# S5 mixer: state-to-output matmuls on block-diagonal state tiles, with new PSUM banks for y and the conv LayerNorm statistics

A Trainium2 kernel in raw Bass, reviewed for correctness before it was run.

## The reference

~~~python
import math
import jax, jax.numpy as jnp
from jax import lax
import numpy as np
D_MODEL = 1024
BATCH = 1
SEQ = 512
DEPTH = 1
CHUNK = 64
D_MIX = D_MODEL
D_SSM = D_MIX // 2
SSM_GROUP = 16
N_SSM_GROUPS = D_SSM // SSM_GROUP
SSM_STATE = 64
D_CONV = D_MIX - D_SSM
CONV_WIDTH = 31
D_IN_PROJ = D_SSM + 2 * D_CONV
PEER_HEADS = 8
PEER_KEYS = 128
PEER_EXPERTS = PEER_KEYS * PEER_KEYS
PEER_TOPK = 16
PEER_DKEY = 256
PEER_HALF = PEER_DKEY // 2
PEER_BLOCK = 128
EPS = 1e-6
DT_MIN = 0.001
DT_MAX = 0.1
kernel_name = "hybrid_s5_conformer_peer_block"
def rmsnorm(x, g):
    xf = x.astype(jnp.float32)
    out = xf * lax.rsqrt(jnp.mean(xf * xf, axis=-1, keepdims=True) + EPS) * g.astype(jnp.float32)
    return out.astype(x.dtype)
def s5_mixer(u, lam_re, lam_im, log_dt, b_re, b_im, c_re, c_im, d_skip, glu_w, glu_b):
    bsz, seq, _ = u.shape
    f32 = jnp.float32
    ug = u.astype(f32).reshape(bsz, seq, N_SSM_GROUPS, SSM_GROUP)
    lr = lam_re.astype(f32)
    li = lam_im.astype(f32)
    dt = jnp.exp(log_dt.astype(f32))[:, None]
    mag = jnp.exp(lr * dt)
    ang = li * dt
    lb_re = mag * jnp.cos(ang)
    lb_im = mag * jnp.sin(ang)
    num_re = lb_re - 1.0
    num_im = lb_im
    den = lr * lr + li * li
    f_re = (num_re * lr + num_im * li) / den
    f_im = (num_im * lr - num_re * li) / den
    br = b_re.astype(f32)
    bi = b_im.astype(f32)
    bb_re = f_re[..., None] * br - f_im[..., None] * bi
    bb_im = f_re[..., None] * bi + f_im[..., None] * br
    bu_re = jnp.einsum('blgh,gph->blgp', ug, bb_re)
    bu_im = jnp.einsum('blgh,gph->blgp', ug, bb_im)
    a_re = jnp.broadcast_to(lb_re[None, None], (1, seq, N_SSM_GROUPS, SSM_STATE))
    a_im = jnp.broadcast_to(lb_im[None, None], (1, seq, N_SSM_GROUPS, SSM_STATE))
    def combine(e1, e2):
        a1r, a1i, b1r, b1i = e1
        a2r, a2i, b2r, b2i = e2
        return (a1r * a2r - a1i * a2i,
                a1r * a2i + a1i * a2r,
                a2r * b1r - a2i * b1i + b2r,
                a2r * b1i + a2i * b1r + b2i)
    _, _, s_re, s_im = lax.associative_scan(combine, (a_re, a_im, bu_re, bu_im), axis=1)
    y = (jnp.einsum('blgp,ghp->blgh', s_re, c_re.astype(f32))
         - jnp.einsum('blgp,ghp->blgh', s_im, c_im.astype(f32))
         + d_skip.astype(f32).reshape(N_SSM_GROUPS, SSM_GROUP) * ug)
    y = jax.nn.gelu(y, approximate=False)
    gate = jnp.einsum('blgh,ghk->blgk', y, glu_w.astype(f32)) + glu_b.astype(f32).reshape(N_SSM_GROUPS, SSM_GROUP)
    y = y * jax.nn.sigmoid(gate)
    return y.reshape(bsz, seq, D_SSM).astype(u.dtype)
def conformer_conv(v, g, conv_w, conv_b, ln_g, ln_b):
    h = v * jax.nn.sigmoid(g)
    h = lax.conv_general_dilated(
        h, conv_w[:, None, :], window_strides=(1,), padding=[(CONV_WIDTH - 1, 0)],
        dimension_numbers=('NWC', 'WIO', 'NWC'), feature_group_count=D_CONV) + conv_b
    hf = h.astype(jnp.float32)
    mu = jnp.mean(hf, axis=-1, keepdims=True)
    var = jnp.mean(jnp.square(hf - mu), axis=-1, keepdims=True)
    hn = (hf - mu) * lax.rsqrt(var + EPS) * ln_g.astype(jnp.float32) + ln_b.astype(jnp.float32)
    return jax.nn.silu(hn).astype(v.dtype)
def peer_ffn(xn, w_q, sub_k1, sub_k2, u_tab, v_tab):
    bsz, seq, d = xn.shape
    xt = xn.reshape(-1, PEER_BLOCK, d)
    k1 = sub_k1.astype(jnp.float32)
    k2 = sub_k2.astype(jnp.float32)
    def block(xb):
        q = (xb @ w_q).astype(jnp.float32).reshape(PEER_BLOCK, PEER_HEADS, 2, PEER_HALF)
        s1 = jnp.einsum('thk,nk->thn', q[:, :, 0], k1)
        s2 = jnp.einsum('thk,nk->thn', q[:, :, 1], k2)
        v1, i1 = lax.top_k(s1, PEER_TOPK)
        v2, i2 = lax.top_k(s2, PEER_TOPK)
        cand = (v1[..., :, None] + v2[..., None, :]).reshape(PEER_BLOCK, PEER_HEADS, PEER_TOPK * PEER_TOPK)
        sc, ci = lax.top_k(cand, PEER_TOPK)
        e1 = jnp.take_along_axis(i1, ci // PEER_TOPK, axis=-1)
        e2 = jnp.take_along_axis(i2, ci % PEER_TOPK, axis=-1)
        eid = e1 * PEER_KEYS + e2
        gates = jax.nn.softmax(sc, axis=-1)
        u_sel = u_tab[eid]
        act = jax.nn.gelu(jnp.einsum('td,thkd->thk', xb, u_sel).astype(jnp.float32), approximate=False)
        w = (gates * act).astype(xb.dtype)
        return jnp.einsum('thk,thkd->td', w, v_tab[eid])
    out = lax.map(block, xt)
    return out.reshape(bsz, seq, d)
def setup_inputs(seed: int = 0) -> dict:
    key = jax.random.key(seed)
    ks = jax.random.split(key, 24)
    f32 = jnp.float32
    nrm = lambda k, shape, s: (jax.random.normal(k, shape, f32) * s).astype(f32)
    L_, G, P, H = DEPTH, N_SSM_GROUPS, SSM_STATE, SSM_GROUP
    x = jax.random.normal(ks[0], (BATCH, SEQ, D_MODEL), f32)
    norm1_g = 1.0 + nrm(ks[1], (L_, D_MODEL), 0.02)
    w_in = nrm(ks[2], (L_, D_MODEL, D_IN_PROJ), D_MODEL ** -0.5)
    lam_re = -0.5 + nrm(ks[3], (L_, G, P), 0.01)
    lam_im = math.pi * jnp.arange(P, dtype=f32)[None, None, :] + nrm(ks[4], (L_, G, P), 0.01)
    log_dt = jax.random.uniform(ks[5], (L_, G), f32, math.log(DT_MIN), math.log(DT_MAX))
    ssm_b_re = nrm(ks[6], (L_, G, P, H), (2.0 * H) ** -0.5)
    ssm_b_im = nrm(ks[7], (L_, G, P, H), (2.0 * H) ** -0.5)
    ssm_c_re = nrm(ks[8], (L_, G, H, P), (2.0 * P) ** -0.5)
    ssm_c_im = nrm(ks[9], (L_, G, H, P), (2.0 * P) ** -0.5)
    ssm_d = nrm(ks[10], (L_, D_SSM), 1.0)
    glu_w = nrm(ks[11], (L_, G, H, H), H ** -0.5)
    glu_b = nrm(ks[12], (L_, D_SSM), 0.02)
    conv_w = nrm(ks[13], (L_, CONV_WIDTH, D_CONV), CONV_WIDTH ** -0.5)
    conv_b = nrm(ks[14], (L_, D_CONV), 0.02)
    conv_ln_g = 1.0 + nrm(ks[15], (L_, D_CONV), 0.02)
    conv_ln_b = nrm(ks[16], (L_, D_CONV), 0.02)
    w_out = nrm(ks[17], (L_, D_MIX, D_MODEL), D_MIX ** -0.5)
    norm2_g = 1.0 + nrm(ks[18], (L_, D_MODEL), 0.02)
    peer_wq = nrm(ks[19], (L_, D_MODEL, PEER_HEADS * PEER_DKEY), D_MODEL ** -0.5)
    peer_k1 = nrm(ks[20], (L_, PEER_KEYS, PEER_HALF), PEER_HALF ** -0.5)
    peer_k2 = nrm(ks[21], (L_, PEER_KEYS, PEER_HALF), PEER_HALF ** -0.5)
    peer_u = nrm(ks[22], (L_, PEER_EXPERTS, D_MODEL), D_MODEL ** -0.5)
    kv, kf = jax.random.split(ks[23])
    peer_v = nrm(kv, (L_, PEER_EXPERTS, D_MODEL), 0.5)
    final_g = 1.0 + nrm(kf, (D_MODEL,), 0.02)
    return {"x": x, "norm1_g": norm1_g, "w_in": w_in, "lam_re": lam_re, "lam_im": lam_im,
            "log_dt": log_dt, "ssm_b_re": ssm_b_re, "ssm_b_im": ssm_b_im, "ssm_c_re": ssm_c_re,
            "ssm_c_im": ssm_c_im, "ssm_d": ssm_d, "glu_w": glu_w, "glu_b": glu_b,
            "conv_w": conv_w, "conv_b": conv_b, "conv_ln_g": conv_ln_g, "conv_ln_b": conv_ln_b,
            "w_out": w_out, "norm2_g": norm2_g, "peer_wq": peer_wq, "peer_k1": peer_k1,
            "peer_k2": peer_k2, "peer_u": peer_u, "peer_v": peer_v, "final_g": final_g}
def reference(x, norm1_g, w_in, lam_re, lam_im, log_dt, ssm_b_re, ssm_b_im, ssm_c_re, ssm_c_im,
              ssm_d, glu_w, glu_b, conv_w, conv_b, conv_ln_g, conv_ln_b, w_out, norm2_g,
              peer_wq, peer_k1, peer_k2, peer_u, peer_v, final_g):
    for l in range(DEPTH):
        h = rmsnorm(x, norm1_g[l])
        z = h @ w_in[l]
        u_ssm = z[..., :D_SSM]
        v_conv = z[..., D_SSM:D_SSM + D_CONV]
        g_conv = z[..., D_SSM + D_CONV:]
        y_ssm = s5_mixer(u_ssm, lam_re[l], lam_im[l], log_dt[l], ssm_b_re[l], ssm_b_im[l],
                         ssm_c_re[l], ssm_c_im[l], ssm_d[l], glu_w[l], glu_b[l])
        y_conv = conformer_conv(v_conv, g_conv, conv_w[l], conv_b[l], conv_ln_g[l], conv_ln_b[l])
        x = x + jnp.concatenate([y_ssm, y_conv], axis=-1) @ w_out[l]
        x = x + peer_ffn(rmsnorm(x, norm2_g[l]), peer_wq[l], peer_k1[l], peer_k2[l], peer_u[l], peer_v[l])
    return rmsnorm(x, final_g)
_drawn_inputs = setup_inputs
def setup_inputs(seed=0):
    import zlib
    import numpy as np
    out = dict(_drawn_inputs(seed))
    spreads = {}
    factors = {'lam_re': 200.0,
     'glu_b': 5.871,
     'final_g': 21.493,
     'lam_im': 16.087,
     'log_dt': 15.995,
     'ssm_b_re': 22.163,
     'ssm_b_im': 21.469,
     'ssm_c_re': 22.646,
     'ssm_c_im': 24.207}
    for name, (base, spread) in spreads.items():
        noise = np.random.default_rng([zlib.crc32(name.encode()), seed]).standard_normal(out[name].shape)
        drawn = base * np.exp(spread * noise) if base else spread * noise
        out[name] = __import__('jax').numpy.asarray(drawn.astype(out[name].dtype))
    for name, factor in factors.items():
        out[name] = (out[name] * factor).astype(out[name].dtype)
    return out
~~~

## The kernel before

This version passed the check below.

Parts that the change does not touch are left out, as marked.

~~~python
from contextlib import ExitStack
import numpy as np
import concourse.bass as bass
from concourse import mybir
F32 = mybir.dt.float32
F32R = mybir.dt.float32r
F16 = mybir.dt.float16
U32 = mybir.dt.uint32
ALU = mybir.AluOpType
ACT = mybir.ActivationFunctionType
AX_X = mybir.AxisListType.X
P = 128
D = 1024
T = 512
NC = D // P
GROUPS, CH, STATE = 32, 16, 64
PAIRS = GROUPS // 2
SUB = P // CH
NSUB = T // SUB
CT = 4
GPT = GROUPS // CT
WIDTH = 31
DCT = 3
GP_TAP = 21
PAD = WIDTH - 1
HEADS, KEYS, TOPK = 8, 128, 16
TB = T // P
EPS = 1e-6
WIN, WOUT, WQ = 0, 12, 20
UT = WQ + 2 * HEADS
VT = UT + KEYS
NTILES = VT + KEYS
ALONE = 32
STEP_TOK = 8
SPREAD = T // STEP_TOK
GROUP = 4
GCH = 64
PIECES = 4
OH = 4
GSCALE = 16384.0
GLU_AT = 3
SCAN_AT = 13
EXP_AT = 18
V_G1, V_G2, V_GF, V_CB, V_LG, V_LB, V_D, V_GB, V_CW = 0, 8, 16, 24, 28, 32, 36, 40, 44
NV = V_CW + CT * WIDTH
S_LR, S_LI, S_DT, S_BR, S_BI, S_CR, S_CI = 0, 16, 32, 48, 304, 560, 816
NS = 1072
NEG = -3.0e38
TWO_PI = (6.28125, 0.0019350051879882812, 3.019916050e-07)
MAGIC = 12582912.0
PI_IN = 3.1415925
def wait(eng, sem, value):
    if not (isinstance(value, int) and value <= 0):
        eng.wait_ge(sem, value)
class Chain:
    def __init__(self, eng, sem):
        self.eng, self.sem, self.n = eng, sem, 0
    def step(self, ins):
        ins.then_inc(self.sem, 1)
        self.n += 1
        self.eng.wait_ge(self.sem, self.n)
def build(nc, vecs, ssm, xT, glu_bd, keys, tiles, outT):
    with ExitStack() as ctx:
        def sb(name, shape, dt=F32, c=ctx):
            return c.enter_context(nc.sbuf_tensor(name, shape, dt))
        def sem(name):
            return ctx.enter_context(nc.semaphore(name))
# ... lines 68 to 82 left out
        PS = ctx.enter_context(nc.psum_tensor("PS", [P, 8, T], F32))
        u_scr = nc.dram_tensor("u_scr", [SUB, CH, GROUPS, NSUB], F32).ap()
        y_scr = nc.dram_tensor("y_scr", [SUB, CH, GROUPS, NSUB], F32).ap()
        act_scr = nc.dram_tensor("act_scr", [KEYS, P, T], F32).ap()
        gate_scr = nc.dram_tensor("gate_scr", [P, T // GCH, KEYS * GCH], F32).ap()
        pre = ExitStack()
        prm = sb("prm", [P, NS], F32, pre)
        bd = sb("bd", [P, CT, P], F32, pre)
        xuc = sb("xuc", [P, NC, T], F32, pre)
        hc = sb("hc", [P, CT, PAD + T], F32, pre)
        sg = sb("sg", [P, 2, T], F32, pre)
        names = ("kk", "exps", "phi", "turns", "red", "half", "mag", "sin", "sinh", "cos", "pr", "pi",
                 "fpr", "fpi", "nfpr", "nfpi", "t9")
        tab = {n: sb("tab_" + n, [P, PAIRS, SUB + 1], F32, pre) for n in names}
        rev_r = sb("rev_r", [P, PAIRS, SUB], F32, pre)
        rev_i = sb("rev_i", [P, PAIRS, SUB], F32, pre)
        small = sb("small", [P, 12, PAIRS], F32, pre)
        cp_r = sb("cp_r", [P, PAIRS, SUB + 1, CH], F32, pre)
        cp_i = sb("cp_i", [P, PAIRS, SUB + 1, CH], F32, pre)
        m1 = sb("m1", [P, 2, PAIRS, P], F32, pre)
        rot_r = sb("rot_r", [P, PAIRS, NSUB + 1], F32, pre)
        rot_i = sb("rot_i", [P, PAIRS, NSUB + 1], F32, pre)
        big = sb("big", [P, 8320], F32, pre)
        prod = sb("prod", [P, 2, T], F32, pre)
        pre.close()
        u_t = xuc[:, 0:CT, :]
        cv = xuc[:, CT:NC, :]
        gp_taps = [(DCT, k) for k in range(WIDTH)] + [(DCT - 1, k) for k in range(GP_TAP, WIDTH)]
        gp_sum = {DCT: cv[:, DCT, :], DCT - 1: sg[:, 0, :]}
        m2 = x2[:].rearrange("p c t -> p (c t)").rearrange("p (g m) -> p g m", g=GROUPS)
        tmp = big[:, 0:PAIRS * (SUB + 1) * CH]
        kimp = big[:, 0:4096].rearrange("p (g m) -> p g m", g=GROUPS)
        za, zb, zc, zt = (big[:, i * 1024:(i + 1) * 1024] for i in range(4))
        ysb = big[:, 0:2048]
        sq = big[:, 4096:8192].rearrange("p (c t) -> p c t", c=NC)
        ab_r = big[:, 4096:6144].rearrange("p (a j h) -> p a j h", a=PAIRS, j=SUB)
        ab_i = big[:, 6144:8192].rearrange("p (a j h) -> p a j h", a=PAIRS, j=SUB)
        u_sub = big[:, 4096:6144].rearrange("p (g c) -> p g c", g=GROUPS)
        sp_r = big[:, 6144:7184].rearrange("p (a c) -> p a c", a=PAIRS)
        sp_i = big[:, 7184:8224].rearrange("p (a c) -> p a c", a=PAIRS)
        y_t = big[:, 4096:6144].rearrange("p (a t) -> p a t", a=CT)
        peer = ExitStack()
        act_sb = sb("act_sb", [P, 2, T], F32, peer)
        q_sb = sb("q_sb", [P, 2, T], F32, peer)
        oh_1 = sb("oh_1", [P, OH, GROUP, KEYS], F16, peer)
        oh_gh = sb("oh_gh", [P, OH, GROUP, KEYS], F16, peer)
        oh_gl = sb("oh_gl", [P, OH, GROUP, KEYS], F16, peer)
        iota_h = sb("iota_h", [P, KEYS], F16, peer)
        e1T = sb("e1T", [P, P], F32, peer)
        e2T = sb("e2T", [P, P], F32, peer)
        gT = sb("gT", [P, P], F32, peer)
        ghT = sb("ghT", [P, P], F16, peer)
        ghTf = sb("ghTf", [P, P], F32, peer)
        glT = sb("glT", [P, P], F32, peer)
        topv = sb("topv", [P, 2, TB, TOPK], F32, peer)
# ... lines 138 to 181 left out
            "sq_done", "ms_done", "std_done", "rhs_hi_done", "rhs_done"))
        dt_done, angle_done, trig_done, tab_done, ab_done, cp_done = map(sem, (
            "dt_done", "angle_done", "trig_done", "tab_done", "ab_done", "cp_done"))
        m1_part, m1_out, k_part, k_out, m2_zero, m2_in = map(sem, (
            "m1_part", "m1_out", "k_part", "k_out", "m2_zero", "m2_in"))
        u_stored, u_in, z_done, z_read, sp_done, m2_used, y_done, y_out, y_stored, y_in = map(sem, (
            "u_stored", "u_in", "z_done", "z_read", "sp_done", "m2_used", "y_done", "y_out", "y_stored", "y_in"))
        ypre_done, gelu_done, glu_done, gsig_done, yssm_done = map(sem, (
            "ypre_done", "gelu_done", "glu_done", "gsig_done", "yssm_done"))
        tap_done = [sem(f"tap_done{a}") for a in range(DCT)]
        h_ready, pool_chain, sig_done, prod_done, prod_used, cv3_done = map(sem, (
            "h_ready", "pool_chain", "sig_done", "prod_done", "prod_used", "cv3_done"))
        mean_done, xc_done, csq_done, var_done, cstd_done, hn_done, silu_done = map(
            sem, ("mean_done", "xc_done", "csq_done", "var_done",
                  "cstd_done", "hn_done", "silu_done"))
        half_done, x2_done = sem("half_done"), sem("x2_done")
        sq2_done, ms2_done, std2_done, xn_done, xhi_done, xn_ready = map(sem, (
            "sq2_done", "ms2_done", "std2_done", "xn_done", "xhi_done", "xn_ready"))
        s_done, s_out, top_done, key_done, sub_done, exp_done, sel_done, selT_done, selT_out, wt_part = map(sem, (
            "s_done", "s_out", "top_done", "key_done", "sub_done", "exp_done", "sel_done", "selT_done", "selT_out",
            "wt_part"))
        oh_done = [sem(f"oh_done{s}") for s in range(OH)]
        g_mm = [sem(f"g_mm{s}") for s in range(OH)]
        g_out = [sem(f"g_out{s}") for s in range(OH)]
        g_stored = [sem(f"g_stored{s}") for s in range(2)]
        ga_in = [sem(f"ga_in{s}") for s in range(2)]
        wt_done = [sem(f"wt_done{s}") for s in range(2)]
        peer_done, fin_done, fsq_done, fms_done, fstd_done, out_ready, out_stored = map(sem, (
            "peer_done", "fin_done", "fsq_done", "fms_done", "fstd_done", "out_ready", "out_stored"))
        block = ctx.enter_context(nc.Block())
        TURN_TILES = SPREAD // TB
        TILE_GROUPS = STEP_TOK // GROUP
        SLOT_USES = P // GROUP // OH
        R_WOUT, R_WQ, R_U, R_V = WOUT // 2, WQ // 2, UT // 2, VT // 2
        R_SPREAD = R_U + ALONE // 2
        R_REST = R_SPREAD + SPREAD // 2
        @block.sync
        def _(sp):
# ... lines 220 to 245 left out
            sp.wait_ge(m1_part, 8)
            sp.dma_start(u_sub, u_scr.rearrange("j h g c -> (j h) g c")).then_inc(u_in, 16)
            sp.wait_ge(m2_zero, 1)
            sp.wait_ge(k_out, 8)
            for j in range(SUB):
                n = (SUB - j) * CH
                sp.dma_start(m2[j * CH:(j + 1) * CH, :, j * CH:P], kimp[0:CH, :, 0:n]).then_inc(m2_in, 16)
            load(R_WOUT + 1, 0)
            load(R_WOUT + 1, 1)
            sp.wait_ge(m2_used, 1)
            sp.dma_start(x2[:], xT).then_inc(x_again, 16)
            sp.wait_ge(y_out, 4)
            sp.dma_start(y_scr.rearrange("i h g c -> (i h) (g c)"), ysb).then_inc(y_stored, 16)
            sp.wait_ge(y_stored, 16)
            for q in range(GPT):
# ... lines 261 to 338 left out
        def _(pool):
            def split_lo(r, s):
                pool.wait_ge(hi_done[s], r + 1)
                pool.tensor_tensor(w_lo[:, s, :], raw[:, s, :], w_hi[:, s, :].bitcast(F32), ALU.subtract
                                   ).then_inc(lo_done[s], 1)
# ... lines 344 to 351 left out
            pool.iota(tab["kk"][:], [[0, PAIRS], [1, SUB + 1]], base=0, channel_multiplier=0,
                      allow_small_or_imprecise_dtypes=True).then_inc(iota_ok, 1)
            pool.memset(ones[:], 1.0).then_inc(const_ok, 1)
            pool.memset(epsc[:], EPS).then_inc(const_ok, 1)
            pool.memset(ident[:], 0.0).then_inc(const_ok, 1)
            pool.wait_ge(const_ok, 3)
            pool.affine_select(out=ident[:], in_=ident[:], compare_op=ALU.not_equal, fill=1.0, base=0,
                               pattern=[[-1, P]], channel_multiplier=1).then_inc(const_ok, 1)
            pool.memset(hc[:, :, 0:PAD], 0.0).then_inc(const_ok, 1)
            pool.iota(iota_row[:], [[1, P]], base=0, channel_multiplier=0,
                      allow_small_or_imprecise_dtypes=True).then_inc(const_ok, 1)
            pool.iota(iota16[:], [[1, TOPK]], base=0, channel_multiplier=0,
                      allow_small_or_imprecise_dtypes=True).then_inc(const_ok, 1)
            pool.memset(m2, 0.0).then_inc(m2_zero, 1)
            chain = Chain(pool, pool_chain)
            step, tt = chain.step, pool.tensor_tensor
# ... lines 368 to 374 left out
            t9 = tmp.rearrange("p (a k h) -> p a k h", a=PAIRS, k=SUB + 1)
            pool.wait_ge(prm_in, 16)
            pool.wait_ge(tab_done, 1)
            pool.wait_ge(ms_done, 1)
            tt(ab_r, *outer(rev_r[:], cols(S_BR)), ALU.mult)
            step(tt(t8, *outer(rev_i[:], cols(S_BI)), ALU.mult))
            step(tt(ab_r, ab_r, t8, ALU.subtract))
            tt(ab_i, *outer(rev_r[:], cols(S_BI)), ALU.mult)
            step(tt(t8, *outer(rev_i[:], cols(S_BR)), ALU.mult))
            step(tt(ab_i, ab_i, t8, ALU.add))
            pool.sem_inc(ab_done, 1)
            tt(cp_r[:], *outer(tab["fpr"][:], cols(S_CR)), ALU.mult)
            step(tt(t9, *outer(tab["fpi"][:], cols(S_CI)), ALU.mult))
            step(tt(cp_r[:], cp_r[:], t9, ALU.subtract))
            tt(cp_i[:], *outer(tab["nfpr"][:], cols(S_CI)), ALU.mult)
            step(tt(t9, *outer(tab["nfpi"][:], cols(S_CR)), ALU.mult))
            tt(cp_i[:], cp_i[:], t9, ALU.add).then_inc(cp_done, 1)
            split_lo(R_WOUT, 0)
            split_lo(R_WOUT, 1)
            n = 0
            for i, (a, k) in enumerate(gp_taps):
                if gp_taps[i - 1][0] == a:
                    pool.wait_ge(prod_done, i + 1)
                    wait(pool, prod_used, n)
                    tt(gp_sum[a], gp_sum[a], prod[:, n % 2, :], ALU.add).then_inc(prod_used, 1)
                    n += 1
            for r in range(R_WOUT + 1, R_WQ):
                split_lo(r, 0)
                split_lo(r, 1)
            with pool.Fori(R_WQ, NTILES // 2) as r:
                split_lo(r, 0)
                split_lo(r, 1)
        @block.scalar
        def _(act):
            def split_hi(r, s):
                wait(act, mm_done[s], r)
                act.wait_ge(raw_full[s], r * 16 + 16)
                act.activation(w_hi[:, s, :], raw[:, s, :], ACT.Copy).then_inc(hi_done[s], 1)
            act.wait_ge(vec_in, 16)
            for c in range(NC):
# ... lines 415 to 421 left out
            act.wait_ge(prm_in, 16)
            act.activation(small[:, 0, :], prm[:, S_DT:S_DT + PAIRS], ACT.Exp).then_inc(dt_done, 1)
            act.wait_ge(angle_done, 1)
            act.activation(tab["mag"][:], tab["exps"][:], ACT.Exp).then_inc(trig_done, 1)
# ... lines 426 to 428 left out
            act.wait_ge(const_ok, 7)
            act.activation(rstd[:], PS[:, 2, :], ACT.Sqrt, bias=epsc[:], scale=1.0 / D).then_inc(std_done, 1)
            for n in range(WOUT):
                split_hi(n // 2 + 1, n % 2)
                if n >= CT and n % 2 == 1:
                    a = (n - CT) // 2
                    act.wait_ge(evacuated[1], CT // 2 + a + 1)
                    act.activation(sg[:, a % 2, :], sg[:, a % 2, :], ACT.Sigmoid).then_inc(sig_done, 1)
            for k in range(8):
                act.wait_ge(m1_part, k + 1)
                act.activation(m1[:, k // 4, (k % 4) * 4:(k % 4) * 4 + 4, :].rearrange("p a m -> p (a m)"),
                               PS[:, 4 + k % 4, :], ACT.Copy).then_inc(m1_out, 1)
            n_ring = 0
            def tap_product(i):
# ... lines 443 to 448 left out
                    n_ring += 1
                w0 = V_CW + a * WIDTH + k
                act.activation(dst, hc[:, a, k:k + T], ACT.Copy, scale=vec[:, w0:w0 + 1]).then_inc(prod_done, 1)
            for k in range(8):
                act.wait_ge(k_part, k + 1)
                g0 = (k // 2) * 8
                act.activation(kimp[0:CH, g0:g0 + 8, :].rearrange("p (a e) m -> p e a m", e=2)[:, k % 2],
                               PS[0:CH, 4 + k % 4, :].rearrange("p (a m) -> p a m", a=4), ACT.Copy).then_inc(k_out, 1)
                if k == 0:
                    act.wait_ge(h_ready, 1)
                tap_product(k)
            for i in range(8, len(gp_taps)):
                tap_product(i)
            act.wait_ge(y_done, 1)
            for b in range(4):
                act.activation(ysb.rearrange("p (b a e c) -> p e b a c", b=2, a=PAIRS // 2, e=2)[:, b // 2, b % 2],
                               PS[:, 4 + b, :].rearrange("p (a c) -> p a c", c=NSUB), ACT.Copy).then_inc(y_out, 1)
            for a in range(CT):
                act.wait_ge(xc_done, a + 1)
                act.activation(hc[:, a, 0:T], cv[:, a, :], ACT.Square).then_inc(csq_done, 1)
            act.wait_ge(var_done, 1)
            act.activation(sg[:, 0, :], PS[:, 3, :], ACT.Sqrt, bias=epsc[:], scale=1.0 / T).then_inc(cstd_done, 1)
            for a in range(CT):
                act.wait_ge(hn_done, a + 1)
                act.activation(cv[:, a, :], cv[:, a, :], ACT.Silu, bias=vec[:, V_LB + a:V_LB + a + 1],
                               scale=vec[:, V_LG + a:V_LG + a + 1]).then_inc(silu_done, 1)
            for a in range(CT):
                act.wait_ge(silu_done, a + 1)
                act.activation(rhs_hi[:, CT + a, :], cv[:, a, :], ACT.Copy).then_inc(rhs_hi_done, 1)
            split_hi(R_WOUT + 1, 0)
            for a in range(CT):
                act.wait_ge(ypre_done, a + 1)
                act.activation(y_t[:, a, :], y_t[:, a, :], ACT.Gelu).then_inc(gelu_done, 1)
            split_hi(R_WOUT + 1, 1)
            split_hi(R_WOUT + 2, 0)
            for a in range(CT):
                act.wait_ge(glu_done, a + 1)
                act.activation(ysb[:, a * T:(a + 1) * T], PS[:, 4 + a, :], ACT.Sigmoid,
                               bias=vec[:, V_GB + a:V_GB + a + 1]).then_inc(gsig_done, 1)
            for a in range(CT):
                act.wait_ge(yssm_done, a + 1)
# ... lines 490 to 493 left out
            for n in range(NC // 2):
                r, s = R_WOUT + (n + 4) // 2, n % 2
                split_hi(r + 1, s)
                act.wait_ge(x2_done, NC // 2 + n + 1)
                act.activation(sq[:, 2 * n, :], x2[:, 2 * n, :], ACT.Square).then_inc(sq2_done, 1)
                act.wait_ge(evacuated[s], r + 1)
                act.activation(sq[:, 2 * n + 1, :], x2[:, 2 * n + 1, :], ACT.Square).then_inc(sq2_done, 1)
            act.wait_ge(ms2_done, 1)
            act.activation(rstd[:], PS[:, 4, :], ACT.Sqrt, bias=epsc[:], scale=1.0 / D).then_inc(std2_done, 1)
            for c in range(NC):
                act.wait_ge(xn_done, c + 1)
                act.activation(rhs_hi[:, c, :], sq[:, c, :], ACT.Copy).then_inc(xhi_done, 1)
            with act.Fori(0, HEADS) as it:
                for s in range(2):
                    act.wait_ge(mm_done[s], it + (R_WQ + 1))
                    act.activation(q_sb[:, s, :], PS[:, s, :], ACT.Copy).then_inc(evacuated[s], 1)
                    split_hi(it + (R_WQ + 1), s)
                for s in range(2):
                    act.wait_ge(s_done, it * 2 + (s + 1))
                    act.activation(s_all[:, bass.ds(it * 2 + s, 1), :].rearrange("p a t -> p (a t)"),
                                   PS[:, 4 + s, :], ACT.Copy).then_inc(s_out, 1)
            def u_step(r, k, s):
                act.wait_ge(mm_done[s], r + 1)
# ... lines 517 to 529 left out
            with act.Fori(0, TB) as it:
                for q in range(TURN_TILES):
# ... lines 532 to 536 left out
                    for b in range(TILE_GROUPS):
                        t0, o = w * STEP_TOK + b * GROUP, (q % 2) * TILE_GROUPS + b
                        act.wait_ge(g_mm[o], it * SLOT_USES + (q // 2 + 2))
                        act.activation(gst[:, half, :, t0:t0 + GROUP].rearrange("p i t -> p t i"),
                                       PS[:, 2 + o, :].rearrange("p (t i) -> p t i", t=GROUP), ACT.Copy,
                                       scale=1.0 / GSCALE).then_inc(g_out[o], 1)
            with act.Fori(0, (KEYS - ALONE - SPREAD) // 2) as it:
                for s in range(2):
# ... lines 545 to 551 left out
            act.wait_ge(fms_done, 1)
            act.activation(rstd[:], PS[:, 0, :], ACT.Sqrt, bias=epsc[:], scale=1.0 / D).then_inc(fstd_done, 1)
        @block.tensor
        def _(pe):
            def product(r, s, out, ready=None, n0=0):
                pe.wait_ge(hi_done[s], r + 1)
                pe.wait_ge(lo_done[s], r + 1)
# ... lines 559 to 565 left out
                mm.then_inc(mm_done[s], 1)
            def stream(r, s, ready=None, n0=0):
                wait(pe, evacuated[s], r)
                product(r, s, PS[:, s, :], ready, n0)
# ... lines 570 to 592 left out
                    for ri, (b0, cp) in enumerate(((S_BR, cp_r), (S_BI, cp_i))):
                        mm = pe.matmul(PS[0:CH, 4 + k % 4, w * P:(w + 1) * P],
                                       prm[rows, b0 + a * CH:b0 + (a + 1) * CH],
                                       cp[rows, a, 0:SUB, :].rearrange("p k h -> p (k h)"),
                                       start=(ri == 0), stop=(ri == 1))
                mm.then_inc(k_part, 1)
            pe.wait_ge(u_in, 16)
            pe.wait_ge(k_out, 8)
            for ri in range(2):
                for g in range(GROUPS):
                    a, rows = g // 2, slice((g % 2) * STATE, (g % 2 + 1) * STATE)
                    mm = pe.matmul(PS[rows, 4 + 2 * ri + a // 8, (a % 8) * NSUB:(a % 8 + 1) * NSUB],
                                   m1[:, ri, a, rows], u_sub[:, g, :], start=True, stop=True)
            mm.then_inc(z_done, 1)
            pe.wait_ge(m2_in, 16 * SUB)
            pe.wait_ge(z_read, 1)
            def y_bank(g):
                a = g // 2
                return PS[:, 4 + 2 * (g % 2) + a // 8, (a % 8) * NSUB:(a % 8 + 1) * NSUB]
            for g in range(GROUPS):
                mm = pe.matmul(y_bank(g), m2[:, g, :], u_sub[:, g, :], start=(g % 16 < 2), stop=False,
                               skip_group_check=True)
            mm.then_inc(m2_used, 1)
            pe.wait_ge(sp_done, 1)
            def from_states(pairs):
                for a in pairs:
                    for cp, sp in ((cp_r, sp_r), (cp_i, sp_i)):
                        for e in range(2):
                            rows = slice(e * STATE, (e + 1) * STATE)
                            mm = pe.matmul(y_bank(2 * a + e), cp[rows, a, 1:SUB + 1, :].rearrange("p k h -> p (k h)"),
                                           sp[rows, a, 0:NSUB], start=False, stop=(cp is cp_i),
                                           skip_group_check=True)
                return mm
            from_states(range(PAIRS)).then_inc(y_done, 1)
            pe.wait_ge(cv3_done, 1)
            for n, a in enumerate((DCT, 0, 1, 2)):
                if a < DCT:
                    pe.wait_ge(tap_done[a], WIDTH if a < DCT - 1 else GP_TAP + 1)
                mm = pe.matmul(PS[:, 2, :], ones[:], cv[:, a, :], start=(n == 0), stop=(n == CT - 1))
            mm.then_inc(mean_done, 1)
            for a in range(CT):
                pe.wait_ge(csq_done, a + 1)
                mm = pe.matmul(PS[:, 3, :], ones[:], hc[:, a, 0:T], start=(a == 0), stop=(a == CT - 1))
            mm.then_inc(var_done, 1)
            def w_out_tile(n):
                r, s, first = R_WOUT + n // 2, n % 2, n % 4 == 0
                pe.wait_ge(evacuated[s], r)
                pe.wait_ge(hi_done[s], r + 1)
                pe.wait_ge(lo_done[s], r + 1)
                for m in range(2):
                    for i in range(CT):
                        if first and m == 0:
                            pe.wait_ge(rhs_done, NC + (n // 4) * CT + i + 1)
                        c, out = CT * (1 - n // 4) + i, PS[:, 2 * s + m, :]
                        cut = slice((m * CT + i) * P, (m * CT + i + 1) * P)
                        pe.matmul(out, w_hi[:, s, cut], rhs_hi[:, c, :], start=(i == 0), stop=False)
                        pe.matmul(out, w_hi[:, s, cut], rhs_lo[:, c, :], start=False, stop=False)
                        mm = pe.matmul(out, w_lo[:, s, cut], rhs_hi[:, c, :], start=False, stop=(i == CT - 1))
                    mm.then_inc(mm_done[s] if m else half_done, 1)
            for n in range(GLU_AT):
                w_out_tile(n)
            pe.wait_ge(bd_in, 16)
            pe.wait_ge(y_out, 4)
            for a in range(CT):
                pe.wait_ge(gelu_done, a + 1)
                pe.matmul(PS[:, 4 + a, :], bd[:, a, :], y_t[:, a, :], start=True, stop=True).then_inc(glu_done, 1)
            for n in range(GLU_AT, 4):
                w_out_tile(n)
# ... lines 661 to 735 left out
        def _(dve):
# ... lines 737 to 743 left out
            def angles():
# ... lines 745 to 755 left out
                step(ts(tab["red"][:], tab["red"][:], PI_IN, -PI_IN, ALU.min, ALU.max))
                ts(tab["half"][:], tab["red"][:], 0.5, None, ALU.mult).then_inc(angle_done, 1)
            def powers():
                dve.wait_ge(trig_done, 3)
# ... lines 760 to 777 left out
            def f_powers():
# ... lines 779 to 786 left out
                for j in range(SUB):
                    dve.tensor_copy(rev_r[:, :, j], tab["pr"][:, :, SUB - 1 - j])
                    ins = dve.tensor_copy(rev_i[:, :, j], tab["pi"][:, :, SUB - 1 - j])
                ins.then_inc(tab_done, 1)
            def rotations(n):
                if n == 1:
# ... lines 793 to 807 left out
            def tap(a, k):
# ... lines 809 to 811 left out
                else:
                    dve.wait_ge(tap_done[a], k)
                    ins = stt(cv[:, a, :], hc[:, a, k:k + T], w, cv[:, a, :], ALU.mult, ALU.add)
                ins.then_inc(tap_done[a], 1)
            def scale_rows(dst, src, g0, done):
                for c in range(NC):
                    stt(dst[:, c, :], src[:, c, :], vec[:, g0 + c:g0 + c + 1], rstd[:], ALU.mult, ALU.mult
                        ).then_inc(done, 1)
            def split_lo(n):
                r, s = n // 2, n % 2
                dve.wait_ge(hi_done[s], r + 1)
                tt(w_lo[:, s, :], raw[:, s, :], w_hi[:, s, :].bitcast(F32), ALU.subtract).then_inc(lo_done[s], 1)
            def gate_h(a):
                dve.wait_ge(sig_done, a + 1)
# ... lines 826 to 831 left out
            for c in range(NC):
                dve.wait_ge(rhs_hi_done, c + 1)
                stt(rhs_lo[:, c, :], xuc[:, c, :], vec[:, V_G1 + c:V_G1 + c + 1], rhs_hi[:, c, :].bitcast(F32),
                    ALU.mult, ALU.subtract).then_inc(rhs_done, 1)
            split_lo(0)
            split_lo(1)
# ... lines 838 to 843 left out
            TAPS_A_TILE = 4
            n_taps = 1
            for n in range(WOUT):
# ... lines 847 to 852 left out
                elif s == 0:
                    tt(hc[:, a, PAD:PAD + T], PS[:, 0, :], rstd[:], ALU.mult).then_inc(evacuated[0], 1)
                else:
                    tt(sg[:, a % 2, :], PS[:, 1, :], rstd[:], ALU.mult).then_inc(evacuated[1], 1)
                if n + 2 < WOUT:
                    split_lo(n + 2)
# ... lines 859 to 876 left out
            taps(1, SCAN_AT, (1, 2))
            dve.wait_ge(z_done, 1)
            dve.wait_ge(m2_in, 16 * SUB)
            z_r = PS[:, 4:6, :].rearrange("p b (a c) -> p (b a) c", a=8)
            z_i = PS[:, 6:8, :].rearrange("p b (a c) -> p (b a) c", a=8)
            v3 = lambda x: x.rearrange("p (a c) -> p a c", a=PAIRS)
            rr, ri = rot_r[:, :, 0:NSUB], rot_i[:, :, 0:NSUB]
            tt(v3(za), z_r, rr, ALU.mult)
            step(tt(v3(zt), z_i, ri, ALU.mult))
            step(tt(za, za, zt, ALU.add))
            tt(v3(zb), z_i, rr, ALU.mult)
            tt(v3(zt), z_r, ri, ALU.mult).then_inc(z_read, 1)
            dve.wait_ge(z_read, 1)
            step(tt(zb, zb, zt, ALU.subtract))
            dve.tensor_copy(v3(zt), tab["mag"][:, :, SUB:SUB + 1].broadcast_to([P, PAIRS, NSUB]))
            step(dve.memset(small[:, 11, :], 0.0))
            step(dve.tensor_copy(v3(zt)[:, :, 0], small[:, 11, :]))
            step(dve.tensor_tensor_scan(zc, zt, za, 0.0, ALU.mult, ALU.add))
            step(dve.tensor_tensor_scan(za, zt, zb, 0.0, ALU.mult, ALU.add))
            dve.tensor_copy(sp_r[:, :, 0], small[:, 11, :])
            dve.tensor_copy(sp_i[:, :, 0], small[:, 11, :])
            tt(v3(zb), v3(zc), rr, ALU.mult)
            step(tt(v3(zt), v3(za), ri, ALU.mult))
            tt(sp_r[:, :, 1:NSUB + 1], v3(zb), v3(zt), ALU.subtract)
            step(tt(sp_i[:, :, 1:NSUB + 1], v3(zc), ri, ALU.mult))
            step(tt(v3(zb), v3(za), rr, ALU.mult))
            tt(sp_i[:, :, 1:NSUB + 1], sp_i[:, :, 1:NSUB + 1], v3(zb), ALU.add).then_inc(sp_done, 1)
            taps(SCAN_AT, GP_TAP, (1, 2))
            dve.wait_ge(prod_used, WIDTH - 1)
            ts(cv[:, DCT, :], cv[:, DCT, :], vec[:, V_CB + DCT:V_CB + DCT + 1], None, ALU.add).then_inc(cv3_done, 1)
            taps(GP_TAP, WIDTH, (1,))
            dve.wait_ge(prod_used, len(gp_taps) - 2)
            dve.wait_ge(tap_done[DCT - 1], GP_TAP)
            tt(cv[:, DCT - 1, :], cv[:, DCT - 1, :], sg[:, 0, :], ALU.add).then_inc(tap_done[DCT - 1], 1)
            dve.wait_ge(mean_done, 1)
            step(ts(sg[:, 1, :], PS[:, 2, :], 1.0 / (CT * P), None, ALU.mult))
            for a in range(CT):
                tt(cv[:, a, :], cv[:, a, :], sg[:, 1, :], ALU.subtract).then_inc(xc_done, 1)
            dve.wait_ge(cstd_done, 1)
            step(dve.reciprocal(sg[:, 0, :], sg[:, 0, :]))
            for a in range(CT):
                dve.wait_ge(csq_done, a + 1)
                dve.wait_ge(xc_done, a + 1)
                tt(cv[:, a, :], cv[:, a, :], sg[:, 0, :], ALU.mult).then_inc(hn_done, 1)
            for a in range(CT):
                dve.wait_ge(rhs_hi_done, NC + a + 1)
                tt(rhs_lo[:, CT + a, :], cv[:, a, :], rhs_hi[:, CT + a, :].bitcast(F32), ALU.subtract
                   ).then_inc(rhs_done, 1)
            def residual(n):
                r, s = R_WOUT + n // 2, n % 2
                if n >= 4:
                    dve.wait_ge(evacuated[s], r - 1)
                dve.wait_ge(half_done, n + 1)
                m = (n % 4) * 2
                tt(x2[:, m, :], PS[:, 2 * s, :], x2[:, m, :], ALU.add).then_inc(x2_done, 1)
                dve.wait_ge(mm_done[s], r + 1)
                tt(x2[:, m + 1, :], PS[:, 2 * s + 1, :], x2[:, m + 1, :], ALU.add).then_inc(evacuated[s], 1)
            dve.wait_ge(y_in, 16 * GPT)
            for a in range(CT):
# ... lines 936 to 940 left out
            for a in range(CT):
                dve.wait_ge(gsig_done, a + 1)
                tt(y_t[:, a, :], y_t[:, a, :], ysb[:, a * T:(a + 1) * T], ALU.mult).then_inc(yssm_done, 1)
            for a in range(CT):
                dve.wait_ge(rhs_hi_done, NC + CT + a + 1)
                order = "p (c i) -> p i c"
                tt(rhs_lo[:, a, :].rearrange(order, i=SUB), y_t[:, a, :].rearrange("p (i c) -> p i c", i=SUB),
                   rhs_hi[:, a, :].bitcast(F32).rearrange(order, i=SUB), ALU.subtract).then_inc(rhs_done, 1)
            for n in range(GLU_AT, NC):
                residual(n)
# ... lines 951 to 953 left out
            for c in range(NC):
                dve.wait_ge(xhi_done, c + 1)
                tt(rhs_lo[:, c, :], sq[:, c, :], rhs_hi[:, c, :].bitcast(F32), ALU.subtract).then_inc(xn_ready, 1)
            blocks = range(TB)
            halves = [(h, b) for h in range(2) for b in blocks]
            STAGES = 11
            with dve.Fori(0, HEADS) as it:
                n = 0
                def stage(ins):
                    nonlocal n
                    n += 1
                    ins.then_inc(top_done, 1)
                    dve.wait_ge(top_done, it * STAGES + n)
                    dve.tensor_copy(gsum[:, 1, 0:1], epsc[:])
# ... lines 968 to 1000 left out
            step(dve.tensor_copy(gsum[:, 0, :], scores[:, :, 0]))
            tt(scores, scores, per_head(gsum[:, 0, :]), ALU.subtract).then_inc(sub_done, 1)
            ci = ci_all[:].rearrange("p b h k -> p b (h k)")
            step(ts(pos[:], ci, 4, None, ALU.logical_shift_right))
# ... lines 1005 to 1027 left out
            with dve.Fori(0, TB) as it:
                for k, src in enumerate((e1, e2, sel_all)):
                    view = src[:] if k < 2 else src[:].rearrange("p b h k -> p b (h k)")
                    ins = dve.tensor_copy(sel_now[:, k, :], view[:, bass.ds(it, 1), :].rearrange("p a n -> p (a n)"))
                ins.then_inc(sel_done, 1)
                dve.wait_ge(selT_done, it + 1)
                dve.tensor_copy(e1T[:], PS[:, 6, 0:P])
                dve.tensor_copy(e2T[:], PS[:, 6, P:2 * P])
                ts(gT[:], PS[:, 6, 2 * P:3 * P], GSCALE, None, ALU.mult)
                ts(ghT[:], PS[:, 6, 2 * P:3 * P], GSCALE, None, ALU.mult).then_inc(selT_out, 1)
                dve.wait_ge(selT_out, it * 2 + 2)
                dve.tensor_copy(ghTf[:], ghT[:])
                tt(glT[:], gT[:], ghT[:], ALU.subtract).then_inc(selT_out, 1)
                dve.wait_ge(selT_out, it * 2 + 3)
                for q in range(TURN_TILES):
                    for b in range(TILE_GROUPS):
                        o = (q % 2) * TILE_GROUPS + b
                        dve.wait_ge(g_mm[o], it * SLOT_USES + (q // 2 + 1))
                        for t in range(GROUP):
# ... lines 1047 to 1049 left out
                            ins = ts(oh_gl[:, o, t, :], iota_h[:], e2T[:, col], glT[:, col],
                                     ALU.is_equal, ALU.mult)
                        ins.then_inc(oh_done[o], 1)
            with dve.Fori(0, KEYS // 4) as it:
                for g in range(2):
# ... lines 1055 to 1066 left out
            for m in range(NC):
                dve.wait_ge(peer_done, m + 1)
                tt(x2[:, m, :], PS[:, m, :], x2[:, m, :], ALU.add).then_inc(fin_done, 1)
            dve.wait_ge(fstd_done, 1)
            step(dve.reciprocal(rstd[:], rstd[:]))
            scale_rows(x2, x2, V_GF, out_ready)
def kernel(**inputs):
# ... lines 1074 to 1106 left out
    for name, arr in (("vecs", vecs), ("ssm", ssm), ("xT", xT), ("glu_bd", glu_bd), ("keys", keys),
                      ("tiles", tiles)):
        arrays[name] = np.ascontiguousarray(arr)
        args.append(nc.dram_tensor(name, arrays[name].shape, F32, kind="ExternalInput").ap())
    outT = nc.dram_tensor("outT", (P, NC, T), F32, kind="ExternalOutput").ap()
# ... lines 1112 to 1116 left out
~~~

## The change

The change halves the matmuls that turn scanned SSM states into outputs. The spent `m1` buffer is zeroed and refilled as one block-diagonal [128, 128] state tile per group pair, so one full-height matmul serves both groups. The outputs move to banks 2, 3, 6 and 7 in plain group order, so the first half of the `m2` products need not wait for the z readout and the evacuation becomes a straight copy. Mean and variance move to banks 4 and 5, and the real-part matmuls may start before the imaginary states are ready.

~~~diff
--- before.py
+++ after.py
@@ -37,8 +37,9 @@
 GCH = 64
 PIECES = 4
 OH = 4
 GSCALE = 16384.0
+ZERO_AT = 16
 GLU_AT = 3
 SCAN_AT = 13
 EXP_AT = 18
 V_G1, V_G2, V_GF, V_CB, V_LG, V_LB, V_D, V_GB, V_CW = 0, 8, 16, 24, 28, 32, 36, 40, 44
@@ -101,9 +102,9 @@
         cp_i = sb("cp_i", [P, PAIRS, SUB + 1, CH], F32, pre)
         m1 = sb("m1", [P, 2, PAIRS, P], F32, pre)
         rot_r = sb("rot_r", [P, PAIRS, NSUB + 1], F32, pre)
         rot_i = sb("rot_i", [P, PAIRS, NSUB + 1], F32, pre)
-        big = sb("big", [P, 8320], F32, pre)
+        big = sb("big", [P, 8192], F32, pre)
         prod = sb("prod", [P, 2, T], F32, pre)
         pre.close()
         u_t = xuc[:, 0:CT, :]
         cv = xuc[:, CT:NC, :]
@@ -113,14 +114,14 @@
         tmp = big[:, 0:PAIRS * (SUB + 1) * CH]
         kimp = big[:, 0:4096].rearrange("p (g m) -> p g m", g=GROUPS)
         za, zb, zc, zt = (big[:, i * 1024:(i + 1) * 1024] for i in range(4))
         ysb = big[:, 0:2048]
+        Y_BANKS = (2, 3, 6, 7)
         sq = big[:, 4096:8192].rearrange("p (c t) -> p c t", c=NC)
         ab_r = big[:, 4096:6144].rearrange("p (a j h) -> p a j h", a=PAIRS, j=SUB)
         ab_i = big[:, 6144:8192].rearrange("p (a j h) -> p a j h", a=PAIRS, j=SUB)
         u_sub = big[:, 4096:6144].rearrange("p (g c) -> p g c", g=GROUPS)
-        sp_r = big[:, 6144:7184].rearrange("p (a c) -> p a c", a=PAIRS)
-        sp_i = big[:, 7184:8224].rearrange("p (a c) -> p a c", a=PAIRS)
+        states_r, states_i = m1[:, 0], m1[:, 1]
         y_t = big[:, 4096:6144].rearrange("p (a t) -> p a t", a=CT)
         peer = ExitStack()
         act_sb = sb("act_sb", [P, 2, T], F32, peer)
         q_sb = sb("q_sb", [P, 2, T], F32, peer)
@@ -193,9 +194,9 @@
             "h_ready", "pool_chain", "sig_done", "prod_done", "prod_used", "cv3_done"))
         mean_done, xc_done, csq_done, var_done, cstd_done, hn_done, silu_done = map(
             sem, ("mean_done", "xc_done", "csq_done", "var_done",
                   "cstd_done", "hn_done", "silu_done"))
-        half_done, x2_done = sem("half_done"), sem("x2_done")
+        half_done, x2_done, states_zero = sem("half_done"), sem("x2_done"), sem("states_zero")
         sq2_done, ms2_done, std2_done, xn_done, xhi_done, xn_ready = map(sem, (
             "sq2_done", "ms2_done", "std2_done", "xn_done", "xhi_done", "xn_ready"))
         s_done, s_out, top_done, key_done, sub_done, exp_done, sel_done, selT_done, selT_out, wt_part = map(sem, (
             "s_done", "s_out", "top_done", "key_done", "sub_done", "exp_done", "sel_done", "selT_done", "selT_out",
@@ -392,8 +393,11 @@
             split_lo(R_WOUT, 0)
             split_lo(R_WOUT, 1)
             n = 0
             for i, (a, k) in enumerate(gp_taps):
+                if i == ZERO_AT:
+                    pool.wait_ge(z_done, 1)
+                    pool.memset(m1[:], 0.0).then_inc(states_zero, 1)
                 if gp_taps[i - 1][0] == a:
                     pool.wait_ge(prod_done, i + 1)
                     wait(pool, prod_used, n)
                     tt(gp_sum[a], gp_sum[a], prod[:, n % 2, :], ALU.add).then_inc(prod_used, 1)
@@ -460,15 +464,14 @@
             for i in range(8, len(gp_taps)):
                 tap_product(i)
             act.wait_ge(y_done, 1)
             for b in range(4):
-                act.activation(ysb.rearrange("p (b a e c) -> p e b a c", b=2, a=PAIRS // 2, e=2)[:, b // 2, b % 2],
-                               PS[:, 4 + b, :].rearrange("p (a c) -> p a c", c=NSUB), ACT.Copy).then_inc(y_out, 1)
+                act.activation(ysb[:, b * T:(b + 1) * T], PS[:, Y_BANKS[b], :], ACT.Copy).then_inc(y_out, 1)
             for a in range(CT):
                 act.wait_ge(xc_done, a + 1)
                 act.activation(hc[:, a, 0:T], cv[:, a, :], ACT.Square).then_inc(csq_done, 1)
             act.wait_ge(var_done, 1)
-            act.activation(sg[:, 0, :], PS[:, 3, :], ACT.Sqrt, bias=epsc[:], scale=1.0 / T).then_inc(cstd_done, 1)
+            act.activation(sg[:, 0, :], PS[:, 5, :], ACT.Sqrt, bias=epsc[:], scale=1.0 / T).then_inc(cstd_done, 1)
             for a in range(CT):
                 act.wait_ge(hn_done, a + 1)
                 act.activation(cv[:, a, :], cv[:, a, :], ACT.Silu, bias=vec[:, V_LB + a:V_LB + a + 1],
                                scale=vec[:, V_LG + a:V_LG + a + 1]).then_inc(silu_done, 1)
@@ -604,36 +607,32 @@
                     mm = pe.matmul(PS[rows, 4 + 2 * ri + a // 8, (a % 8) * NSUB:(a % 8 + 1) * NSUB],
                                    m1[:, ri, a, rows], u_sub[:, g, :], start=True, stop=True)
             mm.then_inc(z_done, 1)
             pe.wait_ge(m2_in, 16 * SUB)
-            pe.wait_ge(z_read, 1)
-            def y_bank(g):
-                a = g // 2
-                return PS[:, 4 + 2 * (g % 2) + a // 8, (a % 8) * NSUB:(a % 8 + 1) * NSUB]
+            def y_part(g, n):
+                b, o = divmod(g, GROUPS // 4)
+                return PS[:, Y_BANKS[b], o * NSUB:(o + n) * NSUB]
             for g in range(GROUPS):
-                mm = pe.matmul(y_bank(g), m2[:, g, :], u_sub[:, g, :], start=(g % 16 < 2), stop=False,
+                if g == GROUPS // 2:
+                    pe.wait_ge(z_read, 1)
+                mm = pe.matmul(y_part(g, 1), m2[:, g, :], u_sub[:, g, :], start=(g % 8 == 0), stop=False,
                                skip_group_check=True)
             mm.then_inc(m2_used, 1)
-            pe.wait_ge(sp_done, 1)
-            def from_states(pairs):
-                for a in pairs:
-                    for cp, sp in ((cp_r, sp_r), (cp_i, sp_i)):
-                        for e in range(2):
-                            rows = slice(e * STATE, (e + 1) * STATE)
-                            mm = pe.matmul(y_bank(2 * a + e), cp[rows, a, 1:SUB + 1, :].rearrange("p k h -> p (k h)"),
-                                           sp[rows, a, 0:NSUB], start=False, stop=(cp is cp_i),
-                                           skip_group_check=True)
-                return mm
-            from_states(range(PAIRS)).then_inc(y_done, 1)
+            for ri, (cp, states) in enumerate(((cp_r, states_r), (cp_i, states_i))):
+                pe.wait_ge(sp_done, ri + 1)
+                for a in range(PAIRS):
+                    mm = pe.matmul(y_part(2 * a, 2), cp[:, a, 1:SUB + 1, :].rearrange("p k h -> p (k h)"),
+                                   states[:, a, :], start=False, stop=(ri == 1), skip_group_check=True)
+            mm.then_inc(y_done, 1)
             pe.wait_ge(cv3_done, 1)
             for n, a in enumerate((DCT, 0, 1, 2)):
                 if a < DCT:
                     pe.wait_ge(tap_done[a], WIDTH if a < DCT - 1 else GP_TAP + 1)
-                mm = pe.matmul(PS[:, 2, :], ones[:], cv[:, a, :], start=(n == 0), stop=(n == CT - 1))
+                mm = pe.matmul(PS[:, 4, :], ones[:], cv[:, a, :], start=(n == 0), stop=(n == CT - 1))
             mm.then_inc(mean_done, 1)
             for a in range(CT):
                 pe.wait_ge(csq_done, a + 1)
-                mm = pe.matmul(PS[:, 3, :], ones[:], hc[:, a, 0:T], start=(a == 0), stop=(a == CT - 1))
+                mm = pe.matmul(PS[:, 5, :], ones[:], hc[:, a, 0:T], start=(a == 0), stop=(a == CT - 1))
             mm.then_inc(var_done, 1)
             def w_out_tile(n):
                 r, s, first = R_WOUT + n // 2, n % 2, n % 4 == 0
                 pe.wait_ge(evacuated[s], r)
@@ -892,25 +891,31 @@
             step(dve.memset(small[:, 11, :], 0.0))
             step(dve.tensor_copy(v3(zt)[:, :, 0], small[:, 11, :]))
             step(dve.tensor_tensor_scan(zc, zt, za, 0.0, ALU.mult, ALU.add))
             step(dve.tensor_tensor_scan(za, zt, zb, 0.0, ALU.mult, ALU.add))
-            dve.tensor_copy(sp_r[:, :, 0], small[:, 11, :])
-            dve.tensor_copy(sp_i[:, :, 0], small[:, 11, :])
             tt(v3(zb), v3(zc), rr, ALU.mult)
             step(tt(v3(zt), v3(za), ri, ALU.mult))
-            tt(sp_r[:, :, 1:NSUB + 1], v3(zb), v3(zt), ALU.subtract)
-            step(tt(sp_i[:, :, 1:NSUB + 1], v3(zc), ri, ALU.mult))
+            def state_parts(states, x, y, op):
+                for e in range(2):
+                    rows = slice(e * STATE, (e + 1) * STATE)
+                    ins = tt(states[rows, :, e * NSUB + 1:(e + 1) * NSUB], v3(x)[rows, :, 0:NSUB - 1],
+                             v3(y)[rows, :, 0:NSUB - 1], op)
+                ins.then_inc(sp_done, 1)
+            dve.wait_ge(states_zero, 1)
+            state_parts(states_r, zb, zt, ALU.subtract)
+            dve.wait_ge(sp_done, 1)
+            tt(v3(zc), v3(zc), ri, ALU.mult)
             step(tt(v3(zb), v3(za), rr, ALU.mult))
-            tt(sp_i[:, :, 1:NSUB + 1], sp_i[:, :, 1:NSUB + 1], v3(zb), ALU.add).then_inc(sp_done, 1)
+            state_parts(states_i, zc, zb, ALU.add)
             taps(SCAN_AT, GP_TAP, (1, 2))
             dve.wait_ge(prod_used, WIDTH - 1)
             ts(cv[:, DCT, :], cv[:, DCT, :], vec[:, V_CB + DCT:V_CB + DCT + 1], None, ALU.add).then_inc(cv3_done, 1)
             taps(GP_TAP, WIDTH, (1,))
             dve.wait_ge(prod_used, len(gp_taps) - 2)
             dve.wait_ge(tap_done[DCT - 1], GP_TAP)
             tt(cv[:, DCT - 1, :], cv[:, DCT - 1, :], sg[:, 0, :], ALU.add).then_inc(tap_done[DCT - 1], 1)
             dve.wait_ge(mean_done, 1)
-            step(ts(sg[:, 1, :], PS[:, 2, :], 1.0 / (CT * P), None, ALU.mult))
+            step(ts(sg[:, 1, :], PS[:, 4, :], 1.0 / (CT * P), None, ALU.mult))
             for a in range(CT):
                 tt(cv[:, a, :], cv[:, a, :], sg[:, 1, :], ALU.subtract).then_inc(xc_done, 1)
             dve.wait_ge(cstd_done, 1)
             step(dve.reciprocal(sg[:, 0, :], sg[:, 0, :]))
~~~

## The check

The check is the build for the chip, then a run in the instruction-level simulator with its race detector on. The run must end, and the outputs must be finite and agree with the reference within bounds. The ways it can end:

A. it passes
B. a data race: two accesses to the same memory (SBUF, PSUM or DRAM) that nothing orders, a PSUM bank conflict among them
C. a semaphore race: a wait that different increments can meet, or an increment or clear that is not ordered with a wait and can change what the wait sees
D. deadlock or hang: instructions wait on each other for ever, whether the build finds the cycle, the simulator stops, or the run times out
E. NaN or inf turns up in an output or on the way
F. wrong values: finite, but they differ from the reference by more than the check allows
G. a read of memory that was never written or still holds another tile's data, or an access out of bounds
H. the build refuses the kernel: no space, an operand or instruction that the hardware rules do not allow, or a check of the builder such as low-precision accumulation
I. the chip stops the program with an error

## The review, before the run

**m1 reuse (highest risk).** ACT writes `m1` (`m1_out`) and the z matmuls read it. Pool then clears it after `pool.wait_ge(z_done, 1)`. PE reaches z only past `pe.wait_ge(k_out, 8)`, and on ACT those copies follow every `m1_out` copy, so the old writes and reads all precede the memset. DVE writes states after `dve.wait_ge(states_zero, 1)`, and PE reads after `sp_done`. Each pair is ordered directly or transitively. When PE reads `m1[:, 0]` after `sp_done` 1, DVE is writing the disjoint `m1[:, 1]`.

**Deadlock through Pool.** Pool stops at tap 16 for `z_done`. That needs eight `k_out`, which ACT interleaves with products 0..7 only. Pool has by then released ring slots through tap 15, so ACT cannot be stuck behind it. `split_lo(R_WOUT, ·)` and `cp_done` come earlier in Pool's stream. PE's z needs nothing later from Pool. `i == 16` occurs once among 41 taps, so `states_zero` rises once. DVE waits on it only after its own `z_done` wait, so no cycle closes.

**State layout.** Chunks are 64 columns. Half e fills columns `e*64+1 .. e*64+63` from scan columns 0..62, and column `e*64` stays zero. That reproduces the old shifted `sp[..., 0:NSUB]`. Off-diagonal blocks are zero, so each 128-row matmul adds only the correct group to each 64-column half. Both halves of `cp` were already used and are finite, so no 0·inf arises. No state column is read unwritten.

**DVE chain.** `zb` and `zt` are complete at the `step`. `dve.wait_ge(sp_done, 1)` protects `zb` before it is overwritten. `zc` is multiplied in place after its last other reader, and the following `step` covers both products. The result is `zc*ri + za*rr`, as before. The operands of each `tt` share start partition 0 or 64.

**sp_done.** Two increments come from one engine in order. PE waits for 1 and then 2, and DVE waits for 1. No other producer is visible.

**PSUM, y banks.** Groups 0..15 go to banks 2 and 3. Bank 2's earlier reader, the ACT rstd square root, precedes `k_out`. Groups 16..31 go to banks 6 and 7 (old z_i) behind `pe.wait_ge(z_read, 1)`, which sits on the last z read. `start=(g % 8 == 0)` clears each bank once before its eight groups, and the other matmuls find clear bits and overwrite. The state matmuls then add over 128 columns whose bits are all set. `o` is at most 6 for even g, so no output crosses a bank. This agrees with the Trainium skill's PSUM page on one clearing matmul per bank.

**PSUM, statistics and later users.** Mean and variance write banks 4 and 5 after PE has passed `z_read`. ACT is then copying 2, 3, 6 and 7, which are disjoint banks. Both readers moved: DVE reads `PS[:, 4, :]` and ACT reads `PS[:, 5, :]`. `w_out_tile(1)` writes banks 2 and 3 before the explicit `y_out` wait. PE has by then waited for `csq_done` 4 and `rhs_done`, which follow the y copies on ACT. The GLU writes to 4..7 follow `y_out` 4 and `gelu_done`, past both statistic reads.

**ysb layout.** Old order (b, a, e, c) is g·64 + c. The new bank b holds groups 8b..8b+7, giving the same order. `ysb` overlays `za`/`zb`, whose last read precedes `sp_done` 2 and so `y_done`.

**big at 8192.** The largest remaining shown slice ends at 8192. Only `prod` moves. The extended life of `m1` ends at `y_done`; the visible peer writes that could alias it come later.

**Numerics.** Per-column accumulation order stays m2, real, imaginary, in fp32.

**Least trust.** The early, ungated writes to banks 2 and 3, and the longer life of `m1`, because some PE and DVE lines are not shown. Nothing shown conflicts.

A 86%, B 5%, C 1%, D 2%, E 0.5%, F 2.5%, G 1%, H 1.5%, I 0.5%

Forecast: A

## The result

The version passed the check.

## Why

No earlier try and no run with a part left out is shown. The pass decides the outcome; the reasons below come from reading the code, and the broken variants named are not run.

**Reuse of `m1`.** ACT writes it, the z matmuls read it, Pool clears it, DVE refills it and PE reads it again. Pool clears after `pool.wait_ge(z_done, 1)`, and the increment sits on the last z matmul. DVE fills after `dve.wait_ge(states_zero, 1)`, and PE reads after `pe.wait_ge(sp_done, ri + 1)`. Without the `z_done` wait the memset would race with the z matmuls. Without the memset's zeros, its `states_zero` increment kept, stale `m1` values would remain in the off-diagonal blocks and in the first column of each half, and the state matmuls would add finite but wrong terms to y.

**No cycle through Pool.** The wait stands before tap 16. The z matmuls need `k_out` at 8, and ACT issues the last of those eight copies before product 7. Pool has already released the ring through tap 15, so ACT reaches that copy without needing anything Pool withholds.

**Block layout.** `NSUB` is 64. Half e writes columns e·64+1 to e·64+63 from scan columns 0 to 62, and column e·64 stays zero. The [128, 128] state tile therefore gives each 64-column half only its own group. `y_part(2 * a, 2)` spans two neighbouring groups in one bank, because an even g gives an offset of at most 6 out of 8.

**Accumulation bits.** Each bank now holds eight consecutive groups, and `start=(g % 8 == 0)` clears each bank exactly once. Keeping the old `g % 16 < 2` would have cleared bank 2 again at g = 1. By the rule on the Trainium skill's PSUM page, the state matmul would then overwrite group 0's `m2` product instead of adding to it. Banks 3 and 7 would have had no clearing matmul for y at all.

**Banks 6 and 7 against z.** Group 16 is the first to land in bank 6, and `if g == GROUPS // 2:` places `pe.wait_ge(z_read, 1)` just before it. Groups 0 to 15 use banks 2 and 3. The earlier reader of bank 2 shown there, the `rstd` square root, precedes `k_out` on ACT. A later wait would have let PE write over z_i while DVE reads it.

**Statistics in banks 4 and 5.** PE goes from `y_done` to the mean with only `cv3_done` and tap waits, and none of them says that ACT has copied y out. In bank 2 the mean could have overwritten y before the copy. Banks 4 and 5 hold only z_r, whose last read carries the `z_read` increment that PE has already waited for. When `w_out_tile(1)` later writes banks 2 and 3, PE has already passed four `csq_done` increments, and ACT makes those after its y copies.

**Scratch order on DVE.** `dve.wait_ge(sp_done, 1)` protects `zb` from being overwritten while the real states are still being formed from it. The `step` on the `zb` product precedes the imaginary `state_parts`.

**Not settled.** The text does not show every line between these points. That the longer life of `m1` meets no early write to any peer tensor that shares its space rests on the pass. No run shows how large the timing margins are.

## On a chip

The simulator pass leaves the real `has_written` behaviour and the speed open; no chip run is shown. The Trainium skill's PSUM page describes the bits as cleared per bank and 32-partition quadrant, which fits the one clearing matmul per bank in this code. In `state_parts` only the second half's write carries the `sp_done` increment, so the first half rests on VectorE finishing in order, as its strict FIFO queue and the hold on a changed start quadrant suggest.

## The review in hindsight

The forecast was right. The deciding step was to follow each changed bank through all its users: the old z banks, the y banks, the moved statistics and `w_out_tile(1)`. The last was the least obvious, since that tile writes banks 2 and 3 before any explicit `y_out` wait. The review closed it through `csq_done` and `rhs_done`, which ACT can only lead to after its y copies. It also worked out the start flags, the column offsets and the Pool wait with numbers.

One small gap is real. Under `sp_done` the review counted "Two increments come from one engine in order". There are four state writes and only two increments: `ins.then_inc(sp_done, 1)` stands after the loop over `e`, so each first-half write signals nothing itself. The step needed a sentence on why the second half's completion covers the first. The gap did not change the outcome.

## What to carry to other kernels

When outputs move to other PSUM banks, recompute which matmul is first in each bank and 32-partition quadrant and compare it with the start flags; an extra clear in the middle of a group can turn an addition into an overwrite with no error.
List every later user of each bank, old and new, and find the wait that follows the last read, even if it is only transitive through another engine's program order.
When a spent buffer becomes a block-diagonal operand, check that the clear waits for the old readers, that the fill waits for the clear, and that every element left unfilled is meant to be zero.
